# A change to a kernel

A Trainium2 kernel in Tile. Each change is traced through the code before it is run; then its result is given, and at the end why.

## The inputs

From the reference program:

~~~python
D_MODEL = 2048
BATCH = 1
SEQ = 512
DEPTH = 1
CHUNK = 64
D_RWKV = D_MODEL // 2
D_HGRN = D_MODEL - D_RWKV
RWKV_HEAD = 64
RWKV_HEADS = D_RWKV // RWKV_HEAD
DECAY_RANK = max(32, int(round(1.8 * D_RWKV ** 0.5 / 32)) * 32)
A_RANK = max(32, int(round(1.8 * D_RWKV ** 0.5 / 32)) * 32)
VRES_RANK = max(32, int(round(1.3 * D_RWKV ** 0.5 / 32)) * 32)
HGRN_EXPAND = 128
HGRN_HEADS = D_HGRN // HGRN_EXPAND
HGRN_HEAD_V = D_HGRN // HGRN_HEADS
RWKV_COLS = 4 * D_RWKV + DECAY_RANK + A_RANK
HGRN_COLS = 4 * D_HGRN
IN_COLS = RWKV_COLS + HGRN_COLS
ALPHA = (2 * DEPTH) ** 0.25
BETA = (8 * DEPTH) ** -0.25
LN_EPS = 1e-5
GN_EPS = 64e-5
RMS_EPS = 1e-5
LB_FLOOR = 1e-30
kernel_name = "rwkv7_hgrn2_parallel_deepnorm"
~~~

The reference program's inputs, by name, type and shape:

~~~text
x: float32 [1, 512, 2048]
w_in: float32 [1, 2048, 8320]
shift_mu: float32 [1, 4224]
w_decay0: float32 [1, 1024]
w_decay_up: float32 [1, 64, 1024]
a0: float32 [1, 1024]
a_up: float32 [1, 64, 1024]
k_k: float32 [1, 1024]
k_a: float32 [1, 1024]
r_k: float32 [1, 1024]
ln_x_w: float32 [1, 1024]
ln_x_b: float32 [1, 1024]
v_mix0: float32 [0, 1024]
v_mix_down: float32 [0, 1024, 32]
v_mix_up: float32 [0, 32, 1024]
lb_logits: float32 [1, 1024]
g_norm_w: float32 [1, 1024]
w_out: float32 [1, 2048, 2048]
ln_w: float32 [1, 2048]
ln_b: float32 [1, 2048]
~~~

## The kernel

This version passes the check below. Parts that the changes do not touch are left out, as marked.

~~~python
import math
import concourse.bass as bass
import concourse.tile as tile
from concourse import mybir
from concourse._compat import with_exitstack
F32 = mybir.dt.float32
F32R = mybir.dt.float32r
U8 = mybir.dt.uint8
AF = mybir.ActivationFunctionType
ALU = mybir.AluOpType
AX = mybir.AxisListType
PSUM = bass.MemoryType.PSUM
P = 128
T = 512
D = 2048
KT = D // P
DR = 1024
NPAIR = 8
NHEAD = 8
C = 64
NCH = T // C
LEVELS = (1, 2, 4, 8, 16)
DECAY = math.exp(-0.5)
ALPHA = 2.0 ** 0.25
LN_EPS = 1e-5
GN_EPS = 64e-5
RMS_EPS = 1e-5
HALF = 1024
PC_MU, PC_W0, PC_A0, PC_KK, PC_KA, PC_RK, PC_GW, PC_GB, PC_LB, PC_HW, NPC = (
    0, 33, 41, 49, 57, 65, 73, 81, 89, 97, 105)
def _order():
    o = [("w", 0)]
    for g in range(NPAIR // 2):
        for p in (2 * g, 2 * g + 1):
            o += [("k", p), ("r", p), ("v", p)]
            if g:
                o.append(("z", p - 2))
        o += [("q", 2 * g), ("f", 2 * g), ("q", 2 * g + 1), ("f", 2 * g + 1)]
        if g % 2 == 0:
            o.append(("i", g // 2))
        o += [("g", 2 * g), ("g", 2 * g + 1)]
    return o + [("z", NPAIR - 2), ("z", NPAIR - 1)]
SETS = {AF.Sigmoid: ("sigmoid",), AF.Tanh: ("exp", "sigmoid"), AF.Exp: ("exp",)}
class Plan:
    AFTER = {"pe": 0.2, "act": 0.145, "dve": 0.13, "pool": 0.06, "dma": 0.0, None: 0.1}
    TO_PE = 0.12
    LEAD = -0.35
    SLACK = 0.6
    EARLY = 0.5
    def __init__(self, room):
        self.clock = {"pe": 0.0, "dve": 0.0, "act": 0.0, "pool": 0.0, "dma": 0.0}
        self.table = None
        self.narrow = False
        self.queues = []
        self.ready, self.busy, self.banks = {}, {}, set()
        self.room = room
        self.slots = {tag: [(0, 0.0)] * n for tag, n in room.items()}
        self.count, self.used = 0, {}
    def start(self, e, op):
        t = 0.0
        for r in op.reads:
            t = max(t, self.seen(r, e))
            if r in self.banks:
                t = max(t, self.done(r, e))
        for w in op.writes:
            t = max(t, self.done(w, e))
        return t
    def done(self, name, e):
        x, by = self.busy.get(name, (0.0, e))
        return (0.0 if e == "pe" else x) if by == e else x + self.AFTER[by]
    def seen(self, name, e):
        x, by = self.ready.get(name, (-1.0, None))
        if by == e == "pe":
            return x
        return x + self.AFTER[by] + (self.TO_PE if e == "pe" else 0.0)
    def turn(self, narrow):
        return 0.0 if narrow == self.narrow else 0.1 if narrow else 0.25
    def best(self, op):
        c = []
        for e, cost, f in op.ways:
            if op.table and self.table not in op.table:
                cost += 1.3
            r = self.start(e, op)
            s = max(r, self.clock[e]) + (self.turn(op.narrow) if e == "pe" else 0.0)
            c.append((s + cost, s, r, e, f))
        return min(c, key=lambda x: x[0])
    def issue(self, op, way=None):
        end, s, r, e, f = way or self.best(op)
        f()
        if e == "pe":
            self.narrow = op.narrow
        if op.table and self.table not in op.table:
            self.table = op.table[0]
        self.clock[e] = end
# ... lines 95 to 100 left out
        for x in op.reads:
            if self.busy.get(x, (0.0, e))[0] <= end:
                self.busy[x] = (end, e)
    def fetched(self, tile, size):
        self.clock["dma"] = max(self.clock["dma"], self.clock["pe"]) + size * 128 / 360e3
        self.ready[tile.tensor.name] = (self.clock["dma"] + 2.0, "dma")
    def queue(self):
        self.queues.append([])
        return self.queues[-1]
    def add(self, queue, gen):
        queue.append([gen, None, False])
    def free(self, tag, n=1):
        return len(self.slots[tag]) >= n
    def step(self, th):
        now = self.clock["pe"]
        gen, item, held = th
# ... lines 117 to 136 left out
    def pump(self):
        moved = False
        for q in self.queues:
            while q and self.step(q[0]):
                moved = True
                if q[0][0] is None:
                    q.pop(0)
        return moved
    def until(self, test):
        idle = 0
        while not test():
            if self.pump():
                idle = 0
            else:
                self.clock["pe"] += 0.05
                idle += 1
                if idle > 4000:
                    raise RuntimeError("no thread can go on")
    def run(self, gen):
        for item in gen:
            if callable(item):
                self.until(item)
            else:
                self.issue(item)
class Op:
    def __init__(self, ways, reads, writes, table=None, narrow=False):
        def key(ap):
            return getattr(ap, "tensor", ap).name
        self.ways, self.table, self.narrow = ways, table, narrow
        self.reads, self.writes = [key(a) for a in reads], [key(a) for a in writes]
@with_exitstack
def mixer_kernel(ctx, tc, x_t, x_r, w_all, par, up, ln_wb, consts, hmask, out):
    nc = tc.nc
    pe, sc_e, dve, pool = nc.tensor, nc.scalar, nc.vector, nc.gpsimd
    cpool = ctx.enter_context(tc.tile_pool(name="cpool", bufs=1))
    spool = ctx.enter_context(tc.tile_pool(name="spool", bufs=1))
    ppool = ctx.enter_context(tc.tile_pool(name="ppool", bufs=1, space=PSUM))
    dpool = ctx.enter_context(tc.tile_pool(name="dpool", bufs=1, space=bass.MemoryType.DRAM))
    ctx.enter_context(tc.manual_schedule())
    uid = [0]
    def nm(s):
        uid[0] += 1
        return f"{s}{uid[0]}"
    PBUFS = {"main": 4, "acc": 2, "mix": 2}
    BUFS = {"t": 20, "q4": 6, "big": 1, "inv": 2, "ia": 1, "g": 4, "wr": 2, "wh": 3, "wl": 3, "pf": 1,
            "pc": 4, "up": 1, "uph": 1, "mv": 4, "rs": 8, "z": 6, "bt": 4, "bd": 4, "rt": 2, "sm": 2, "ksq": 2, "tot": 4, "nr": 2}
    plan = Plan({**BUFS, **PBUFS})
    tags = {}
    def st(tag, shape, dt=F32):
        return spool.tile(shape, dt, tag=tag, name=nm(tag), bufs=BUFS[tag])
    def take(tag, shape=(P, T), dt=F32):
        if not plan.free(tag):
            raise RuntimeError(f"no room: {tag}")
        slot = min(plan.slots[tag])
        plan.slots[tag].remove(slot)
        if tag in PBUFS:
            t = ppool.tile(list(shape), dt, tag=tag, name=nm(tag), bufs=PBUFS[tag])
            plan.banks.add(t.tensor.name)
        else:
            t = st(tag, list(shape), dt)
        name = t.tensor.name
        plan.busy[name] = (slot[1], None)
        tags[name] = tag
        return t
    def drop(*tiles):
        for t in tiles:
            name = t.tensor.name
            plan.slots[tags.pop(name)].append((plan.used.get(name, plan.count), plan.busy[name][0]))
    def room(**need):
        return lambda: all(plan.free(tag, n) for tag, n in need.items())
    def has(S, *names):
        return lambda: all(n in S for n in names)
    def landed(*tiles):
        names = [getattr(t, "tensor", t).name for t in tiles]
        def test():
            now = plan.clock["pe"] + plan.LEAD
            if not plan.free("mix") or min(plan.slots["mix"])[1] + 0.15 > now:
                return False
            return all(n in plan.ready and plan.seen(n, "pe") <= now for n in names)
        return test
    def size(ap):
        n = 1
        for s in ap.shape[1:]:
            n *= s
        return n
    def mm(o, l, r, start=True, stop=True, **kw):
        m, n = size(l), size(r)
        narrow = m < P or l.shape[0] < P
        if r.dtype == F32R:
            cost = n / 2400 + 0.0135
        elif narrow:
            cost = 0.025 if m <= 32 else 0.09 if m <= 64 else 0.16
        else:
            cost = n / 600 + 0.005
        return Op([("pe", cost, lambda: pe.matmul(o, l, r, start=start, stop=stop, **kw))], [l, r], [o],
                  narrow=narrow)
    def tr(o, i):
        return Op([("pe", 0.11, lambda: pe.transpose(o, i, ident))], [i], [o])
    def moved(o, i):
        return 0.1 if o.shape[0] < P else 0.0
    def act_way(o, i, f, scale=1.0, bias=0.0):
        cost = 0.09 + size(o) * 0.00085 + moved(o, i) + (0.06 if isinstance(scale, bass.AP) else 0.0)
        if f == AF.Copy:
            return "act", cost, lambda: sc_e.activation(o, i, f, scale=scale)
        return "act", cost, lambda: sc_e.activation(o, i, f, scale=scale, bias=bias)
    def act(o, i, f, scale=1.0, bias=0.0):
        return Op([act_way(o, i, f, scale, bias)], [i], [o], SETS.get(f))
    def dve_op(reads, o, f, n=None, per=0.00104, base=0.07):
        return Op([("dve", base + (n or size(o)) * per, f)], reads, [o])
    def tt(o, a, b, f=ALU.mult):
        return dve_op([a, b], o, lambda: dve.tensor_tensor(o, a, b, f),
                      base=0.16 if o.shape[0] < P and size(o) == C and o.tensor.name in tags else 0.07)
    def ts(o, a, s1, s2, f1, f2=None):
        if f2 is None:
            return dve_op([a], o, lambda: dve.tensor_scalar(o, a, s1, None, f1), per=0.0008)
        return dve_op([a], o, lambda: dve.tensor_scalar(o, a, s1, s2, f1, f2), per=0.0008)
    def stt(o, a, s, b, f1, f2):
        return dve_op([a, b], o, lambda: dve.scalar_tensor_tensor(o, a, s, b, f1, f2), per=0.00113,
                      base=0.085 if o.shape[0] == P else 0.25 if size(o) == C else 0.165)
    def red(o, i):
        return dve_op([i], o, lambda: dve.tensor_reduce(o, i, AX.X, ALU.add), size(i))
    def cpred(o, m, i):
        return dve_op([i], o, lambda: dve.copy_predicated(o, m, i))
    def dtr(o, i):
        return dve_op([i], o, lambda: dve.transpose(o, i), per=0.0019)
    def dve_tt_way(o, a, b, f=ALU.mult):
        return "dve", 0.08 + size(o) * 0.00105, lambda: dve.tensor_tensor(o, a, b, f)
    def pool_tt_way(o, a, b, f=ALU.mult):
        return "pool", 0.1 + size(o) * 0.0029, lambda: pool.tensor_tensor(o, a, b, f)
    def pool_tt(o, a, b, f):
        return Op([pool_tt_way(o, a, b, f)], [a, b], [o])
    def rsqrt(o, i):
        return Op([("pool", 0.25 + size(o) * 0.19,
                    lambda: pool.tensor_tensor(o, i, mhalf[:, : size(o)], ALU.pow))], [i], [o])
    def memset(o, v):
        return Op([("pool", 0.1, lambda: pool.memset(o, v))], [], [o])
    def copy(o, i, scale=1.0):
        if scale != 1.0:
            f = lambda: dve.tensor_scalar(o, i, scale, None, ALU.mult)
        else:
            f = lambda: dve.tensor_copy(o, i)
        return Op([act_way(o, i, AF.Copy, scale), ("dve", 0.075 + size(o) * 0.00105 + moved(o, i), f)], [i], [o])
    splits = plan.queue()
    evacs = plan.queue()
    def split(hi, lo, raw):
        yield act(hi, raw, AF.Copy)
        yield tt(lo, raw, hi.bitcast(F32), ALU.subtract)
    def wide(tag):
        return spool.tile([P, T], F32R, tag=tag, name=nm(tag), bufs=KT)
    xh, xl = [wide("xh") for _ in range(KT)], [wide("xl") for _ in range(KT)]
    raws, parts = {}, {}
    nload = w_all.shape[0]
    QT = HALF // 2
    def load(j):
        if j < nload:
            raws[j] = st("wr", [P, HALF])
            nc.sync.dma_start(raws[j], w_all[j])
            plan.fetched(raws[j], 4 * HALF)
    def ready(i, tags=("wh", "wl")):
        if i < 2 * nload and i not in parts:
            parts[i] = tuple(st(t, [P, QT], F32R) for t in tags)
            def run():
                yield from split(*parts[i], raws[i // 2][:, i % 2 * QT : i % 2 * QT + QT])
                if i % 2:
                    load(i // 2 + 2)
            plan.add(splits, run())
    def three(ps, lh, ll, rh, rl, first, last):
        n = size(rh)
        for i, (l, r) in enumerate(((lh, rh), (lh, rl), (ll, rh))):
            plan.clock["pe"] += n / 2400 + 0.0135 + plan.turn(False)
            plan.narrow = False
            pe.matmul(ps, l, r, start=first and i == 0, stop=last and i == 2)
            plan.pump()
        if last:
            plan.ready[ps.tensor.name] = plan.busy[ps.tensor.name] = (plan.clock["pe"], "pe")
    def by_now(t):
        n = t.tensor.name
        return n in plan.ready and plan.seen(n, "pe") <= plan.clock["pe"] + plan.LEAD
    def part(i, width):
        ready(i)
        hi, lo = parts[i]
        plan.until(lambda: by_now(lo))
        return (hi.rearrange("p (k c) -> p k c", c=width), lo.rearrange("p (k c) -> p k c", c=width))
    def main_ps(tags=("main",)):
        def test():
            now = plan.clock["pe"]
            return [t for t in tags if plan.free(t) and min(plan.slots[t])[1] + 0.15 <= now]
        plan.until(test)
        return take(min(test(), key=lambda t: min(plan.slots[t])[1]))
    def proj(u, hook=None):
        ps = main_ps()
        for j in range(4):
            if hook:
                hook(j)
            hi, lo = part(4 * u + j, P)
            for kk in range(4):
                if kk == 1:
                    ready(4 * u + j + 1)
                if kk == 2:
                    ready(4 * u + j + 2)
                k = 4 * j + kk
                three(ps, hi[:, kk], lo[:, kk], xh[k], xl[k], k == 0, k == KT - 1)
        return ps
    def rows(q, width, lh, ll, fin, order=range(KT), hook=None, tags=("main",), early=None):
        pss = []
        per = QT // width
        for j in range(KT // per):
            if hook:
                hook(j)
            hi, lo = part(q + j, width)
            for t in range(4):
                if j == 0:
                    pss.append(main_ps(tags)[:, :width])
                if early:
                    for i in early[j][t - 1 : t]:
                        ready(q + i, ("t", "t") if i in IN_T else ("wh", "wl"))
                elif 0 < t < 3:
                    ready(q + j + t)
                sl = slice(t * P, t * P + P)
                for kk in range(per):
                    n = j * per + kk
                    k = order[n]
                    three(pss[t], lh[k][:, sl], ll[k][:, sl], hi[:, kk], lo[:, kk], n == 0, n == KT - 1)
                if j == KT // per - 1:
                    fin(t, pss[t])
    nunit = [0]
    def unit(n=1):
        u = nunit[0]
        nunit[0] += n
        return u
    cst = cpool.tile([P, 3 * P + 32], F32, tag="cst", name="cst")
# ... lines 368 to 371 left out
    reset = cpool.tile([P, T], mybir.dt.bfloat16, tag="reset", name="reset")
    ones_r = cpool.tile([P, P], F32R, tag="ones_r", name="ones_r")
    hm = cpool.tile([P, 16 * len(LEVELS)], U8, tag="hm", name="hm")
    pr = cpool.tile([P, NPC], F32, tag="pr", name="pr")
    om = cpool.tile([P, 33], F32, tag="om", name="om")
    half = cpool.tile([P, 8, 8], F32, tag="half", name="half")
    mhalf = cpool.tile([P, 8], F32, tag="mhalf", name="mhalf")
    lw = cpool.tile([P, 6, 8], F32, tag="lw", name="lw")
    olb, lbm = lw[:, 4], lw[:, 5]
    HW0, HA0, HKA, HRK, HGW, HGB, HHW, HOKA = range(8)
    def hcol(i, p):
        return half[:, i, p : p + 1]
    def pcol(base, p):
        return pr[:, base + p : base + p + 1]
    def constants():
        raw = st("ksq", [P, T])[:, : 16 * len(LEVELS)]
        for t, a in ((pr, par), (cst, consts), (raw, hmask)):
            nc.sync.dma_start(t, a)
            plan.fetched(t, 4 * size(t))
        yield ts(om, pr[:, PC_MU : PC_MU + 33], -1.0, 1.0, ALU.mult, ALU.add)
        for i, c in enumerate((PC_W0, PC_A0, PC_KA, PC_RK, PC_GW, PC_GB, PC_HW)):
            yield ts(half[:, i], pr[:, c : c + 8], 0.5, None, ALU.mult)
        yield ts(half[:, HOKA], half[:, HKA], -1.0, 1.0, ALU.mult, ALU.add)
        yield memset(mhalf, -0.5)
        yield memset(reset, 1.0)
        yield memset(reset[:, ::C], 0.0)
        yield dve_op([raw], hm, lambda: dve.tensor_copy(hm, raw))
        yield act(ones_r, ones_blk, AF.Copy)
    def lower_bounds():
        l = pr[:, PC_LB : PC_LB + 8]
        yield tt(lw[:, 0], l, l, ALU.max)
        yield tt(lw[:, 1], l, lw[:, 0], ALU.subtract)
        yield act(lw[:, 1], lw[:, 1], AF.Exp)
        yield dve_op([lw], lw, lambda: dve.reciprocal(lw[:, 2], lw[:, 1]), 8)
        yield tt(lw[:, 2], lw[:, 2], lw[:, 1])
        yield tt(lw[:, 3], lw[:, 2], lw[:, 2], ALU.subtract)
        yield ts(lw[:, 4], lw[:, 3], -1.0, 1.0, ALU.mult, ALU.add)
        yield ts(lw[:, 5], lw[:, 3], 1e-30, None, ALU.max)
    def chunks(t):
        return t.rearrange("p (c s) -> p c s", s=C)
    asking = [NPAIR + NHEAD // 2]
    def evac_room(n=1):
        return lambda: plan.free("t", n + (4 if asking[0] else 0))
    def shift(ps, col, put):
        def run():
            yield evac_room()
            t = take("t")
            yield act(t, ps, AF.Identity, scale=om[:, col : col + 1])
            yield stt(t[:, 1:], ps[:, : T - 1], pcol(PC_MU, col), t[:, 1:], ALU.mult, ALU.add)
            drop(ps)
            put(t)
        plan.add(evacs, run())
    gated = [None] * KT
    SPILL = (0, 1, 2, 3, 4, 5, 8, 9, 10, 11, 12, 13)
    spill = dpool.tile([len(SPILL), P, T], F32, tag="spill", name="spill")
    def put_gated(k, g):
        gated[k] = g
        if k in SPILL:
            def run():
                yield lambda: by_now(g)
                nc.sync.dma_start(spill[SPILL.index(k)], g)
                drop(g)
            plan.add(stores, run())
    scores = {}
    ups = []
    def next_up():
        if len(ups) < NPAIR:
            upw = take("up", [P, 2, P])
            nc.sync.dma_start(upw, up[len(ups)])
            plan.fetched(upw, 8 * P)
            ups.append(upw)
# ... lines 443 to 446 left out
        yield room(t=3, q4=2, uph=1, pf=1, rs=1, ksq=1)
# ... lines 448 to 467 left out
        yield Op([act_way(sg, sg, AF.Identity, bias=1.0),
                  ("dve", 0.08 + T * 0.0008, lambda: dve.tensor_scalar(sg, sg, 1.0, None, ALU.add))], [sg], [sg])
# ... lines 470 to 475 left out
        yield act(kx2, k, AF.Identity, scale=pcol(PC_KK, p))
        yield landed(kx2)
        pss = take("mix")
# ... lines 479 to 483 left out
        rs = take("rs", [P, 8])
# ... lines 485 to 489 left out
        yield act(sg, sg, AF.Exp, scale=DECAY / 2)
# ... lines 491 to 537 left out
        yield room(ksq=2)
# ... lines 539 to 542 left out
        yield mm(psb, ones_r, rh, stop=False)
        yield mm(psb, ones_r, rl, start=False)
# ... lines 545 to 548 left out
    def rwkv_invert(sc):
        yield room(inv=2)
# ... lines 551 to 569 left out
        yt = tmp[32:64].rearrange("p (i f) -> p i f", f=32)
        def quarters(prod):
            yield landed(sc, tmp)
            pt = take("mix")
            pq = pt.rearrange("p (i f) -> p i f", f=32)
            for j in range(8):
                for g in range(4):
                    yield mm(pq[32 * g : 32 * g + 32, j], *prod(8 * g + j))
            return pt, [pq[32 * g : 32 * g + 32, :8] for g in range(4)]
# ... lines 579 to 587 left out
    def rwkv_scan(S, half, sc):
        yield has(S, "v")
        yield room(z=3, bt=2, bd=2, rt=1)
# ... lines 591 to 594 left out
        bank = {}
        def both(c, of):
            i = half * 16 + 2 * c
            return sc[:, of, i : i + 2].rearrange("p h t -> p (h t)")
        def block(ps, h, o=0):
            return ps[hc[h], o + h * 64 : o + h * 64 + 64]
        def turn(c):
            pb = bank[c] = take("mix")
            yield tr(pb[:, :P], bk[:, c])
            if c % 2 == 0:
                yield tr(pb[:, P : 2 * P], v[:, c * C : (c + 2) * C])
        def turned(c):
            pb = bank.pop(c)
            if c % 2 == 0:
                for j in range(2):
                    yield copy(zs[(c + j) % 3][64:128], pb[64 * j : 64 * j + 64, P : 2 * P])
            yield copy(bts[c % 2], pb[:, :P])
            drop(pb)
        def from_v(c, ps, o):
            yield mm(ps[:, o : o + P], both(c, 0), zs[c % 3])
# ... lines 615 to 621 left out
        ps = take("mix")
# ... lines 623 to 684 left out
        yield room(sm=1, ksq=1)
# ... lines 686 to 698 left out
        yield room(g=1, ksq=1)
# ... lines 700 to 706 left out
        yield act(sz, z, AF.Tanh, scale=0.5)
# ... lines 708 to 717 left out
        done = []
        def run(S, half):
            yield from rwkv_scan(S, half, sc)
            done.append(half)
            if len(done) == 2:
                drop(sc)
            plan.add(finishes, rwkv_finish(S, 2 * grp + half))
        for half in range(2):
            plan.add(scans[half], run(SS[half], half))
    def tiles(t):
        return t.rearrange("p (c t) -> p c t", t=P)
    def hgrn_heads(SS, h0):
        yield lambda: all(has(S, "f", "q")() for S in SS)
        yield room(q4=2, tot=4, nr=2)
# ... lines 732 to 739 left out
        def blocks32(ps, n, k, moving):
            for b in range(16):
                c, g = b // 4, slice(b % 4 * 32, b % 4 * 32 + 32)
                yield mm(ps[g, c * n : c * n + n], k[:, b * 32 : b * 32 + 32], moving(b))
        def merge(near, m, w, scores):
            yield cpred(near.rearrange("p c (b two w) -> p c b two w", two=2, w=w)[:, :, :, 1],
                        hm[:, m * 16 : m * 16 + 16].rearrange("p (b w) -> p b w", w=w)[
                            :, None].to_broadcast([P, 4, 16 // w, w]),
                        scores.rearrange("p c (b w) -> p c b w", w=w))
        yield landed(*ks, *qqs)
        ps = take("mix")
        pss = [ps[:, 192 * i : 192 * i + 192] for i in range(2)]
# ... lines 752 to 815 left out
    def hgrn_out(S, h, q, k, dt_, dg, tot, tots):
        yield room(g=1)
# ... lines 818 to 820 left out
        ps = take("mix")
# ... lines 822 to 826 left out
        yield room(rs=1)
# ... lines 828 to 830 left out
        ps = take("mix")
# ... lines 832 to 846 left out
        rs = take("rs", [P, 8])[:, :4]
# ... lines 848 to 857 left out
        yield has(S, "g")
        yield stt(g, pn, hcol(HHW, h), S["g"], ALU.mult, ALU.mult)
        drop(S["g"], pn, o2)
        put_gated(8 + h, g)
    def silu2(ps, put):
        def run():
            yield evac_room()
            t = take("t")
            yield act(t, ps, AF.Tanh, scale=0.5)
            yield stt(t, t, 1.0, ps, ALU.add, ALU.mult)
            drop(ps)
            put(t)
        plan.add(evacs, run())
    def gates(ps, h, put):
        def run():
            yield evac_room(2)
            f, k = take("t"), take("t")
            yield act(f, ps, AF.Sigmoid)
            yield act(k, ps, AF.Sigmoid, scale=-1.0)
            drop(ps)
            yield ts(f, f, olb[:, h : h + 1], lbm[:, h : h + 1], ALU.mult, ALU.add)
            yield ts(k, k, olb[:, h : h + 1], None, ALU.mult)
            put(f, k)
        plan.add(evacs, run())
    scans = [plan.queue(), plan.queue()]
    groups, finishes, preps = plan.queue(), plan.queue(), plan.queue()
    heads, stores = plan.queue(), plan.queue()
    u0, u1 = unit(), unit()
    zero, warm = take("q4", [P, P]), take("mix", [P, P])
    WARM, T0 = 9, 4.0
    dve.memset(zero, 0.0)
    for _ in range(WARM):
        pe.matmul(warm, zero, zero)
    plan.clock["pe"] = T0
    plan.busy[warm.tensor.name] = (T0, "pe")
    drop(zero, warm)
    def first(q, tag):
        if q >= 4:
            raw = take("g")
        elif q % 2 == 0:
            raws[q // 2] = st("wr", [P, HALF])
            raw = raws[q // 2][:, :QT]
        else:
            raw = raws[q // 2][:, QT:]
        src = w_all[q // 2, :, q % 2 * QT : q % 2 * QT + QT]
        def bring(c0, c1):
            nc.sync.dma_start(raw[:, c0:c1], src[:, c0:c1])
            plan.fetched(raw, 4 * (c1 - c0))
            def run():
                if q not in parts:
                    parts[q] = tuple(st(t, [P, QT], F32R) for t in ((tag, tag) if tag else ("wh", "wl")))
                hi, lo = parts[q]
                yield from split(hi[:, c0:c1], lo[:, c0:c1], raw[:, c0:c1])
                if c1 < QT:
                    return
                if q >= 4:
                    drop(raw)
                elif q % 2:
                    load(2 * u1 + 2 + q // 2)
            return run
        return bring
    def token(k):
        raw = take("t")
        nc.sync.dma_start(raw, x_t[:, k])
        plan.fetched(raw, 4 * T)
        def run():
            yield from split(xh[k], xl[k], raw)
            drop(raw)
        return run
    plan.clock["dma"] = 0.7
    arrive = []
    def fetch(k):
        a = []
        if k % 4 == 0:
            w0, w1 = first(4 * u0 + k // 4, None), first(4 * u1 + k // 4, "q4")
        if k == 0:
            a = [w0(0, P), token(k), w1(0, P), w0(P, QT), w1(P, QT)]
        elif k % 4 == 0:
            a = [w0(0, QT), token(k), w1(0, QT)]
        else:
            a = [token(k)]
        arrive.append(a)
    for k in range(12):
        fetch(k)
    ps0, ps1 = main_ps(), main_ps()
    queued = 0
    for k in range(KT):
        while queued < min(k + 5, KT):
            for run in arrive[queued]:
                plan.add(splits, run())
            queued += 1
        if 2 <= k < 6:
            plan.until(room(t=1))
            fetch(k + 10)
        if k == 6:
            plan.add(evacs, constants())
        if k >= 13:
            ready(4 * u1 + k - 9)
        qs = (4 * u0 + k // 4, 4 * u1 + k // 4)
        plan.until(lambda: by_now(xl[k]) and all(q in parts and by_now(parts[q][1]) for q in qs))
        for ps, q in zip((ps0, ps1), qs):
            hi, lo = (a.rearrange("p (k c) -> p k c", c=P) for a in parts[q])
            three(ps, hi[:, k % 4], lo[:, k % 4], xh[k], xl[k], k == 0, k == KT - 1)
    wah, aah, wlo, alo = (cpool.tile([P, T], F32R, tag=n, name=n) for n in ("wah", "aah", "wlo", "alo"))
    W = {}
    def put_wa(t):
        def run():
            f = take("t")
            lo, hi = slice(0, 64), slice(64, 128)
            yield act(f[lo], t[lo], AF.Tanh)
            yield act(f[hi], t[lo], AF.Tanh)
            yield act(wah, f, AF.Copy)
            yield memset(wlo[hi].bitcast(F32), 0.0)
            yield memset(alo[lo].bitcast(F32), 0.0)
            yield tt(wlo[lo], f[lo], wah[lo].bitcast(F32), ALU.subtract)
            yield copy(t[lo], t[hi])
            yield act(aah, t, AF.Copy)
            yield tt(alo[hi], t[hi], aah[hi].bitcast(F32), ALU.subtract)
            drop(t, f)
            W["wa"] = True
            yield from lower_bounds()
        plan.add(evacs, run())
    shift(ps0, 32, put_wa)
    gh, gl = [None] * KT, [None] * KT
    korder = list(range(6)) + list(range(8, 14)) + [14, 6, 15, 7]
    asked, whole = [], []
    def reload(n):
        while len(asked) < min(n, KT):
            k = korder[len(asked)]
            asked.append(k)
            if k in SPILL:
                plan.until(lambda: gated[k] is not None and plan.free("t", 1))
                gated[k] = take("t")
                nc.sync.dma_start(gated[k], spill[SPILL.index(k)])
                plan.fetched(gated[k], 4 * T)
    def split_gated(n):
        while len(whole) < min(n, KT):
            k = korder[len(whole)]
            reload(len(whole) + 5)
            plan.until(lambda: gated[k] is not None)
            gh[k], gl[k] = wide("xh"), wide("xl")
            plan.run(split(gh[k], gl[k], gated[k]))
            drop(gated[k])
            whole.append(k)
    def begin_out(j):
        reload(4)
        if j:
            split_gated(j)
    col0 = {"r": 0, "k": 8, "v": 16, "z": 24}
    SS = [{} for p in range(NPAIR)]
    HS = [{} for _ in range(NHEAD)]
    for name, j in _order()[1:]:
        if name == "i":
            ia = []
            def used(ia=ia):
                ia.append(None)
                if len(ia) == 5:
                    drop(ia[0])
            def fin(t, ps, ia=ia, j=j, used=used):
                def run():
                    if t == 0:
                        yield room(ia=1)
                        ia.append(take("ia", [P, 4, T]))
                    yield copy(ia[0][:, t], ps)
                    drop(ps)
                    if t == 3:
                        for S in HS[4 * j : 4 * j + 4]:
                            S.update(i=ia[0], used=used)
                plan.add(evacs, run())
            rows(4 * unit(4), T, xh, xl, fin)
            continue
        if name == "k":
# ... lines 1030 to 1033 left out
            if j % 2 == 0:
                plan.add(heads, hgrn_heads(HS[j : j + 2], j))
        if (name, j) == ("k", 0):
            ps = ps1
        else:
            ps = proj(unit(), begin_out if (name, j) == ("z", NPAIR - 1) else None)
        if name in col0:
            shift(ps, col0[name] + j, lambda t, S=SS[j], n=name: S.__setitem__(n, t))
        elif name == "f":
            gates(ps, j, lambda f, k, S=HS[j]: S.update(f=f, k=k))
        else:
            silu2(ps, lambda t, S=HS[j], n=name: S.__setitem__(n, t))
    sums, earlies, norms = plan.queue(), plan.queue(), plan.queue()
    stats = cpool.tile([P, 4, 5, 6], F32, tag="stats", name="stats")
    ys = [[None] * 4 for _ in range(4)]
    yt = []
    lnw = []
    POOL_COLS = (768, 640, 512, 512)
    blocks = [(0, 512), (512, 512), (1024, 512), (1536, 256), (1792, 256)]
    def keyed(op, reads, writes):
        op.reads, op.writes = reads, writes
        return op
    def cuts(c0, c1):
        return [(max(c0, d * T), min(c1, d * T + T)) for d in range(4) if max(c0, d * T) < min(c1, d * T + T)]
    def y_keys(t, c0, c1):
        return [f"y{t}_{c}" for c in range(c0 // 64, c1 // 64)]
    def premultiply(t, c0, c1):
        c0 = max(c0, POOL_COLS[t])
        if c0 < c1:
            y, w = ys[t][c0 // T][:, c0 % T : (c1 - 1) % T + 1], lnw[0][:, 0, c0:c1]
            k = y_keys(t, c0, c1)
            yield keyed(Op([dve_tt_way(y, y, w), pool_tt_way(y, y, w)], [], []), k, k)
    def finish(t):
        mv, rs = take("mv", [P, 4]), take("rs", [P, 1])
        k_st, k_mv, k_v, k_n, k_r, k_m = ([f"{n}{t}"] for n in ("stat", "mean", "var", "neg", "rstd", "bias"))
        yield keyed(Op([("dve", 0.1, lambda: dve.bn_aggr(mv[:, 0:2], stats[:, t]))], [], []), k_st, k_mv + k_v)
        yield keyed(ts(mv[:, 1:2], mv[:, 1:2], LN_EPS, None, ALU.add), k_v, k_v)
        yield keyed(ts(mv[:, 2:3], mv[:, 0:1], -1.0, None, ALU.mult), k_mv, k_n)
        yield keyed(rsqrt(rs, mv[:, 1:2]), k_v, k_r)
        def columns(c0, c1):
            y = ys[t][c0 // T][:, c0 % T : (c1 - 1) % T + 1]
            return y, lnw[0][:, 0, c0:c1], lnw[0][:, 1, c0:c1], out[t * P : t * P + P, c0:c1], y_keys(t, c0, c1)
        def early():
            yield keyed(pool_tt(mv[:, 3:4], mv[:, 2:3], rs, ALU.mult), k_n + k_r, k_m)
            for c0, c1 in cuts(0, POOL_COLS[t]):
                y, w, b, o, k = columns(c0, c1)
                n = c1 - c0
                yield keyed(Op([("act", 0.28 + n * 0.00083, lambda: sc_e.activation(
                    y, y, AF.Identity, scale=rs, bias=mv[:, 3:4]))], [], []), k + k_r + k_m, k)
                yield keyed(pool_tt(y, y, w, ALU.mult), k, k)
                yield keyed(pool_tt(y, y, b, ALU.add), k, k)
                nc.sync.dma_start(o, y)
        def late():
            cols = [columns(*c) for c in cuts(POOL_COLS[t], D)]
            yield from premultiply(t, *last_cols)
            for i in range(len(cols) + 1):
                if i < len(cols):
                    y, w, b, o, k = cols[i]
                    yield keyed(stt(y, w, mv[:, 2:3], y, ALU.mult, ALU.add), k + k_n, k)
                if i:
                    y, w, b, o, k = cols[i - 1]
                    yield keyed(stt(y, y, rs, b, ALU.mult, ALU.add), k + k_r, k)
                    nc.scalar.dma_start(o, y)
        plan.add(earlies, early())
        plan.add(norms, late())
    last_cols = (blocks[4][0], D)
    def row_out(t, b, ps, xr, last=True):
        c0, n = blocks[b]
        d, o = c0 // T, c0 % T
        if o == 0:
            ys[t][d] = yt[4 * t + d]
        y = ys[t][d][:, o : o + n]
        k = y_keys(t, c0, c0 + n)
        def run():
            yield keyed(stt(y, xr[:, o : o + n], ALPHA, ps, ALU.mult, ALU.add),
                        [xr.tensor.name, ps.tensor.name], k + [y.tensor.name])
            drop(ps)
            if last:
                drop(xr)
            plan.add(sums, rest())
            if b == 4:
                plan.add(sums, finish(t))
        def rest():
            yield keyed(Op([("dve", 0.07 + n * 0.00105, lambda: dve.bn_stats(stats[:, t, b], y))], [], []),
                        k, [f"stat{t}"])
            if b < 4:
                yield from premultiply(t, c0, c0 + n)
        plan.add(evacs, run())
    def residual(t, c0, n):
        xr = take("g")
        nc.sync.dma_start(xr, x_r[t, :, c0 : c0 + n])
        plan.fetched(xr, 4 * n)
        return xr
    xrs = {}
    def fin(t, ps, b):
        c0, n = blocks[b]
        if b == 0 and t == 0:
            for i in range(8):
                y2 = take("q4" if i < 6 else "inv", [P, 2, T])
                yt.extend((y2[:, 0], y2[:, 1]))
        row_out(t, b, ps, xrs[t], n == T)
    def ahead(j, b):
        if b == 0:
            split_gated(j + 2)
            if j == 8:
                plan.until(room(big=1))
                lnw.append(take("big", [P, 2, D]))
                nc.sync.dma_start(lnw[0], ln_wb[None].to_broadcast([P, 2, D]))
                plan.fetched(lnw[0], 8 * D)
        c0, n = blocks[b]
        t = j - (KT // 2 if n == T else 0) - 3
        if 0 <= t < 4:
            plan.until(room(g=1))
            xrs[t] = residual(t, c0, T)
    IN_T = (3, 4, 8, 9, 10, 11, 12, 13)
    early = ((2, 3, 4), (5,), (6,), (7, 8), (9, 10), (11, 12), (13, 14), (15,))
    for b in range(4):
        w = blocks[b][1]
        rows(4 * unit(w // P), w, gh, gl, lambda t, ps, b=b: fin(t, ps, b), korder, lambda j, b=b: ahead(j, b),
             ("main", "acc", "mix") if b else ("main",), early if b == 3 else None)
    last = 4 * unit(2)
    for t in range(4):
        sl = slice(t * P, t * P + P)
        ps = main_ps(("main", "acc", "mix"))[:, :256]
        for n, k in enumerate(korder):
            hi, lo = part(last + n // 2, 256)
            three(ps, gh[k][:, sl], gl[k][:, sl], hi[:, n % 2], lo[:, n % 2], n == 0, n == KT - 1)
        row_out(t, 4, ps, xrs[t])
    plan.until(lambda: not any(plan.queues))
def _layout(inputs):
    import numpy as np
    f = {k: np.asarray(v) for k, v in inputs.items()}
    x = f["x"][0]
    x_t = np.ascontiguousarray(x.T.reshape(KT, P, T).transpose(1, 0, 2))
    x_r = np.ascontiguousarray(x.reshape(4, P, D))
    w, wo = f["w_in"][0], f["w_out"][0]
    hg = 4 * DR + P
    units = []
    def cols(m, c0, n, per):
        a = m[:, c0 : c0 + n].reshape(KT // per, per, P, n).transpose(0, 2, 1, 3)
        units.append(a.reshape(KT // per, P, per * n))
    first = {"w": 4 * DR, "r": 0, "k": DR, "v": 2 * DR, "z": 3 * DR,
             "q": hg, "f": hg + DR, "i": hg + 2 * DR, "g": hg + 3 * DR}
    for name, j in _order():
        n = T if name == "i" else P
        cols(w, first[name] + j * n, n, HALF // n)
    k_order = list(range(6)) + list(range(8, 14)) + [14, 6, 15, 7]
    wo = wo.reshape(KT, P, D)[k_order].reshape(D, D)
    for d in range(3):
        cols(wo, d * T, T, 2)
    for d in (1536, 1792):
        cols(wo, d, 256, 4)
    w_all = np.concatenate(units, 0)
    def ch(a):
        return a.reshape(-1, P).T
    par = np.concatenate(
        [ch(f["shift_mu"][0])]
        + [ch(f[n][0]) for n in ("w_decay0", "a0", "k_k", "k_a", "r_k", "ln_x_w", "ln_x_b",
                                 "lb_logits", "g_norm_w")], 1)
    wu, au = (f[n][0].reshape(64, NPAIR, P).transpose(1, 0, 2) for n in ("w_decay_up", "a_up"))
    up = np.stack([np.concatenate([a, a], 1) for a in (wu, au)], 2)
    ln_wb = np.stack([f["ln_w"][0], f["ln_b"][0]], 0)
    e = np.arange(P)
    ident = np.eye(P, dtype=np.float32)
    blk = e[:, None] // 64 == e[None, :] // 64
    s, t = e[:, None] % 64, e[None, :] % 64
    strict = (s < t).astype(np.float32)
    m = np.where(e[None, :] < 64, np.where(e[:, None] < 64, -strict, strict), (s <= t))
    eye32 = e[:, None] % 32 == np.arange(32)
    consts = np.concatenate([ident, blk, m, eye32], 1).astype(np.float32)
    hm = []
    for b in LEVELS:
        odd = np.arange(32).reshape(-1, 2, b)[:, 1].reshape(-1)
        hm.append((e[:, None] % 32 // b == odd[None, :] // b - 1).astype(np.float32))
    hm = np.concatenate(hm, 1)
    arrs = dict(x_t=x_t, x_r=x_r, w_all=w_all, par=par, up=up, ln_wb=ln_wb, consts=consts, hmask=hm)
    return {k: np.ascontiguousarray(v) for k, v in arrs.items()}
def kernel(**inputs):
    import numpy as np
    import concourse.bacc as bacc
    from concourse.bass_utils import run_bass_kernel_spmd
    arrays = _layout(inputs)
    nc = bacc.Bacc("TRN2", target_bir_lowering=False, num_devices=1, dynamic_dma_scratch_size=1024)
    args = [
        nc.dram_tensor(n, a.shape, mybir.dt.from_np(a.dtype), kind="ExternalInput").ap()
        for n, a in arrays.items()
    ]
    out = nc.dram_tensor("out", (T, D), F32, kind="ExternalOutput").ap()
    with tile.TileContext(nc) as tc:
        mixer_kernel(tc, *args, out)
    r = run_bass_kernel_spmd(nc, [arrays], core_ids=[0])
    return np.asarray(r.results[0]["out"]).reshape(1, T, D)
~~~

## The check

Each version is built for the chip and then run in the instruction-level simulator with its race detector on. The run must end, and the outputs must be finite and agree with the reference within bounds. A version can fail by a data race, a semaphore race, a deadlock, NaN or inf, wrong values, a read of memory that it has not written, or a refusal by the build. The simulator fills memory that was never written with NaN and refuses most reads of bytes that still belong to an earlier tile. Tile gives a tile its slot at its first write; tiles of one tag take their slots in the order in which the code first writes them, while other ready work may be reordered; a deadlock over slots is found when the kernel is built.

## Change 1, to the kernel above

~~~diff
--- before.py
+++ after.py
@@ -40,6 +40,9 @@
             o.append(("i", g // 2))
         o += [("g", 2 * g), ("g", 2 * g + 1)]
     return o + [("z", NPAIR - 2), ("z", NPAIR - 1)]
+def _last_quarters():
+    o = [(d, n) for n in range(13) for d in (2, 3)]
+    return o + [(2, 13), (2, 14), (2, 15), (3, 13), (3, 14), (3, 15)]
 SETS = {AF.Sigmoid: ("sigmoid",), AF.Tanh: ("exp", "sigmoid"), AF.Exp: ("exp",)}
 class Plan:
     AFTER = {"pe": 0.2, "act": 0.145, "dve": 0.13, "pool": 0.06, "dma": 0.0, None: 0.1}
@@ -292,11 +295,13 @@
             raws[j] = st("wr", [P, HALF])
             nc.sync.dma_start(raws[j], w_all[j])
             plan.fetched(raws[j], 4 * HALF)
-    def ready(i, tags=("wh", "wl")):
+    whole_parts = set()
+    def ready(i, home=None):
         if i < 2 * nload and i not in parts:
-            parts[i] = tuple(st(t, [P, QT], F32R) for t in tags)
+            parts[i] = home() if home else tuple(st(t, [P, QT], F32R) for t in ("wh", "wl"))
             def run():
                 yield from split(*parts[i], raws[i // 2][:, i % 2 * QT : i % 2 * QT + QT])
+                whole_parts.add(i)
                 if i % 2:
                     load(i // 2 + 2)
             plan.add(splits, run())
@@ -315,7 +320,7 @@
     def part(i, width):
         ready(i)
         hi, lo = parts[i]
-        plan.until(lambda: by_now(lo))
+        plan.until(lambda: i in whole_parts and by_now(lo))
         return (hi.rearrange("p (k c) -> p k c", c=width), lo.rearrange("p (k c) -> p k c", c=width))
     def main_ps(tags=("main",)):
         def test():
@@ -337,7 +342,7 @@
                 k = 4 * j + kk
                 three(ps, hi[:, kk], lo[:, kk], xh[k], xl[k], k == 0, k == KT - 1)
         return ps
-    def rows(q, width, lh, ll, fin, order=range(KT), hook=None, tags=("main",), early=None):
+    def rows(q, width, lh, ll, fin, order=range(KT), hook=None, tags=("main",)):
         pss = []
         per = QT // width
         for j in range(KT // per):
@@ -347,10 +352,7 @@
             for t in range(4):
                 if j == 0:
                     pss.append(main_ps(tags)[:, :width])
-                if early:
-                    for i in early[j][t - 1 : t]:
-                        ready(q + i, ("t", "t") if i in IN_T else ("wh", "wl"))
-                elif 0 < t < 3:
+                if 0 < t < 3:
                     ready(q + j + t)
                 sl = slice(t * P, t * P + P)
                 for kk in range(per):
@@ -906,6 +908,7 @@
             def run():
                 if q not in parts:
                     parts[q] = tuple(st(t, [P, QT], F32R) for t in ((tag, tag) if tag else ("wh", "wl")))
+                    whole_parts.add(q)
                 hi, lo = parts[q]
                 yield from split(hi[:, c0:c1], lo[:, c0:c1], raw[:, c0:c1])
                 if c1 < QT:
@@ -1043,122 +1046,155 @@
             gates(ps, j, lambda f, k, S=HS[j]: S.update(f=f, k=k))
         else:
             silu2(ps, lambda t, S=HS[j], n=name: S.__setitem__(n, t))
-    sums, earlies, norms = plan.queue(), plan.queue(), plan.queue()
-    stats = cpool.tile([P, 4, 5, 6], F32, tag="stats", name="stats")
+    sums, norms = plan.queue(), plan.queue()
+    stats = cpool.tile([P, 4, 4, 6], F32, tag="stats", name="stats")
     ys = [[None] * 4 for _ in range(4)]
     yt = []
     lnw = []
-    POOL_COLS = (768, 640, 512, 512)
-    blocks = [(0, 512), (512, 512), (1024, 512), (1536, 256), (1792, 256)]
     def keyed(op, reads, writes):
         op.reads, op.writes = reads, writes
         return op
-    def cuts(c0, c1):
-        return [(max(c0, d * T), min(c1, d * T + T)) for d in range(4) if max(c0, d * T) < min(c1, d * T + T)]
     def y_keys(t, c0, c1):
         return [f"y{t}_{c}" for c in range(c0 // 64, c1 // 64)]
-    def premultiply(t, c0, c1):
-        c0 = max(c0, POOL_COLS[t])
-        if c0 < c1:
-            y, w = ys[t][c0 // T][:, c0 % T : (c1 - 1) % T + 1], lnw[0][:, 0, c0:c1]
-            k = y_keys(t, c0, c1)
-            yield keyed(Op([dve_tt_way(y, y, w), pool_tt_way(y, y, w)], [], []), k, k)
+    def premultiply(t, d):
+        if t == 3 and d < AHEAD:
+            k = y_keys(t, d * T, d * T + T)
+            yield keyed(tt(ys[t][d], ys[t][d], lnw[0][:, 0, d * T : d * T + T]), k, k)
+    AHEAD = 2
     def finish(t):
         mv, rs = take("mv", [P, 4]), take("rs", [P, 1])
         k_st, k_mv, k_v, k_n, k_r, k_m = ([f"{n}{t}"] for n in ("stat", "mean", "var", "neg", "rstd", "bias"))
-        yield keyed(Op([("dve", 0.1, lambda: dve.bn_aggr(mv[:, 0:2], stats[:, t]))], [], []), k_st, k_mv + k_v)
-        yield keyed(ts(mv[:, 1:2], mv[:, 1:2], LN_EPS, None, ALU.add), k_v, k_v)
-        yield keyed(ts(mv[:, 2:3], mv[:, 0:1], -1.0, None, ALU.mult), k_mv, k_n)
+        def columns(d):
+            c0, c1 = d * T, d * T + T
+            return (ys[t][d], lnw[0][:, 0, c0:c1], lnw[0][:, 1, c0:c1], out[t * P : t * P + P, c0:c1],
+                    y_keys(t, c0, c1))
+        def small(op, reads, writes):
+            op.ways = [("dve", 0.07, op.ways[0][2])]
+            return keyed(op, reads, writes)
+        yield keyed(Op([("dve", 0.29, lambda: dve.bn_aggr(mv[:, 0:2], stats[:, t]))], [], []), k_st, k_mv + k_v)
+        yield small(ts(mv[:, 1:2], mv[:, 1:2], LN_EPS, None, ALU.add), k_v, k_v)
         yield keyed(rsqrt(rs, mv[:, 1:2]), k_v, k_r)
-        def columns(c0, c1):
-            y = ys[t][c0 // T][:, c0 % T : (c1 - 1) % T + 1]
-            return y, lnw[0][:, 0, c0:c1], lnw[0][:, 1, c0:c1], out[t * P : t * P + P, c0:c1], y_keys(t, c0, c1)
-        def early():
-            yield keyed(pool_tt(mv[:, 3:4], mv[:, 2:3], rs, ALU.mult), k_n + k_r, k_m)
-            for c0, c1 in cuts(0, POOL_COLS[t]):
-                y, w, b, o, k = columns(c0, c1)
-                n = c1 - c0
-                yield keyed(Op([("act", 0.28 + n * 0.00083, lambda: sc_e.activation(
-                    y, y, AF.Identity, scale=rs, bias=mv[:, 3:4]))], [], []), k + k_r + k_m, k)
-                yield keyed(pool_tt(y, y, w, ALU.mult), k, k)
-                yield keyed(pool_tt(y, y, b, ALU.add), k, k)
-                nc.sync.dma_start(o, y)
-        def late():
-            cols = [columns(*c) for c in cuts(POOL_COLS[t], D)]
-            yield from premultiply(t, *last_cols)
-            for i in range(len(cols) + 1):
-                if i < len(cols):
-                    y, w, b, o, k = cols[i]
-                    yield keyed(stt(y, w, mv[:, 2:3], y, ALU.mult, ALU.add), k + k_n, k)
-                if i:
-                    y, w, b, o, k = cols[i - 1]
-                    yield keyed(stt(y, y, rs, b, ALU.mult, ALU.add), k + k_r, k)
-                    nc.scalar.dma_start(o, y)
-        plan.add(earlies, early())
-        plan.add(norms, late())
-    last_cols = (blocks[4][0], D)
-    def row_out(t, b, ps, xr, last=True):
-        c0, n = blocks[b]
-        d, o = c0 // T, c0 % T
-        if o == 0:
-            ys[t][d] = yt[4 * t + d]
-        y = ys[t][d][:, o : o + n]
-        k = y_keys(t, c0, c0 + n)
+        first = [d for d in range(4) if t == 3 and d < AHEAD]
+        rest = [d for d in range(4) if d not in first]
+        if first:
+            yield small(ts(mv[:, 2:3], mv[:, 0:1], -1.0, None, ALU.mult), k_mv, k_n)
+        def less_mean(d):
+            y, w, b, o, k = columns(d)
+            return keyed(stt(y, w, mv[:, 2:3], y, ALU.mult, ALU.add), k + k_n, k)
+        def weighted(d):
+            y, w, b, o, k = columns(d)
+            return keyed(tt(y, y, w), k, k)
+        def last(d):
+            y, w, b, o, k = columns(d)
+            if d in first:
+                yield keyed(stt(y, y, rs, b, ALU.mult, ALU.add), k + k_r, k)
+            else:
+                yield keyed(tt(y, y, b, ALU.add), k, k)
+            nc.sync.dma_start(o, y)
+        def norm():
+            for d in first:
+                yield less_mean(d)
+            ahead = []
+            for d in first + rest:
+                if d in rest:
+                    yield lambda: f"scaled{t}_{d}" in done
+                    yield weighted(d)
+                ahead.append(d)
+                if len(ahead) > 1:
+                    yield from last(ahead.pop(0))
+            yield from last(ahead.pop(0))
+        plan.add(norms, norm())
+        yield small(stt(mv[:, 3:4], mv[:, 0:1], -1.0, rs, ALU.mult, ALU.mult), k_mv + k_r, k_m)
+        for d in rest:
+            y, w, b, o, k = columns(d)
+            yield keyed(Op([("act", 0.6, lambda y=y: sc_e.activation(
+                y, y, AF.Identity, scale=rs, bias=mv[:, 3:4]))], [], []), k + k_r + k_m, k)
+            done.add(f"scaled{t}_{d}")
+    done = set()
+    def row_out(t, d, ps):
+        y = ys[t][d] = yt[4 * t + d]
+        xr = xrs[t]
+        k = y_keys(t, d * T, d * T + T)
         def run():
-            yield keyed(stt(y, xr[:, o : o + n], ALPHA, ps, ALU.mult, ALU.add),
-                        [xr.tensor.name, ps.tensor.name], k + [y.tensor.name])
-            drop(ps)
-            if last:
-                drop(xr)
+            yield keyed(stt(y, xr, ALPHA, ps, ALU.mult, ALU.add), [xr.tensor.name, ps.tensor.name], k + [y.tensor.name])
+            drop(ps, xr)
             plan.add(sums, rest())
-            if b == 4:
-                plan.add(sums, finish(t))
         def rest():
-            yield keyed(Op([("dve", 0.07 + n * 0.00105, lambda: dve.bn_stats(stats[:, t, b], y))], [], []),
+            yield keyed(Op([("dve", 0.07 + T * 0.00105, lambda: dve.bn_stats(stats[:, t, d], y))], [], []),
                         k, [f"stat{t}"])
-            if b < 4:
-                yield from premultiply(t, c0, c0 + n)
+            if d == 3:
+                yield from finish(t)
+            else:
+                yield from premultiply(t, d)
         plan.add(evacs, run())
-    def residual(t, c0, n):
-        xr = take("g")
-        nc.sync.dma_start(xr, x_r[t, :, c0 : c0 + n])
-        plan.fetched(xr, 4 * n)
-        return xr
     xrs = {}
-    def fin(t, ps, b):
-        c0, n = blocks[b]
-        if b == 0 and t == 0:
+    def residual(t, d):
+        plan.until(room(g=1))
+        xrs[t] = take("g")
+        nc.sync.dma_start(xrs[t], x_r[t, :, d * T : d * T + T])
+        plan.fetched(xrs[t], 4 * T)
+    def fin(t, ps, d):
+        if d == 0 and t == 0:
             for i in range(8):
                 y2 = take("q4" if i < 6 else "inv", [P, 2, T])
                 yt.extend((y2[:, 0], y2[:, 1]))
-        row_out(t, b, ps, xrs[t], n == T)
-    def ahead(j, b):
-        if b == 0:
+        row_out(t, d, ps)
+    def ahead(j, d):
+        if d == 0:
             split_gated(j + 2)
             if j == 8:
                 plan.until(room(big=1))
                 lnw.append(take("big", [P, 2, D]))
                 nc.sync.dma_start(lnw[0], ln_wb[None].to_broadcast([P, 2, D]))
                 plan.fetched(lnw[0], 8 * D)
-        c0, n = blocks[b]
-        t = j - (KT // 2 if n == T else 0) - 3
-        if 0 <= t < 4:
-            plan.until(room(g=1))
-            xrs[t] = residual(t, c0, T)
-    IN_T = (3, 4, 8, 9, 10, 11, 12, 13)
-    early = ((2, 3, 4), (5,), (6,), (7, 8), (9, 10), (11, 12), (13, 14), (15,))
-    for b in range(4):
-        w = blocks[b][1]
-        rows(4 * unit(w // P), w, gh, gl, lambda t, ps, b=b: fin(t, ps, b), korder, lambda j, b=b: ahead(j, b),
-             ("main", "acc", "mix") if b else ("main",), early if b == 3 else None)
-    last = 4 * unit(2)
+        if 0 <= j - KT // 2 - 3 < 4:
+            residual(j - KT // 2 - 3, d)
+    banks = ("main", "acc", "mix")
+    for d in range(2):
+        rows(4 * unit(4), T, gh, gl, lambda t, ps, d=d: fin(t, ps, d), korder, lambda j, d=d: ahead(j, d),
+             banks if d else banks[:1])
+    q0 = 4 * unit(8)
+    seq = _last_quarters()
+    homes = {}
+    def home(n):
+        if n < 10:
+            return lambda: tuple(take("t", (P, QT), F32R) for _ in range(2))
+        if n == 10:
+            return lambda: tuple(take("ksq", (P, QT), F32R) for _ in range(2))
+        if n < 13:
+            def both():
+                if not homes:
+                    homes["ia"] = take("ia", (P, 4, QT), F32R)
+                return homes["ia"][:, 2 * (n - 11)], homes["ia"][:, 2 * (n - 11) + 1]
+            return both
+    def quarters(upto):
+        for i in range(min(upto, len(seq))):
+            d, n = seq[i]
+            ready(q0 + i, home(n) if d == 3 else None)
+    pss = []
+    for j in range(KT):
+        ahead(j, 2)
+        hi, lo = part(q0 + seq.index((2, j)), T)
+        for t in range(4):
+            if j == 0:
+                pss.append(main_ps(banks))
+            if 0 < t < 3:
+                quarters(seq.index((2, j + t)) + 1 if j + t < KT else seq.index((3, j + t - 3)) + 1)
+            sl = slice(t * P, t * P + P)
+            three(pss[t], gh[korder[j]][:, sl], gl[korder[j]][:, sl], hi, lo, j == 0, j == KT - 1)
+            if j == KT - 1:
+                fin(t, pss[t], 2)
     for t in range(4):
         sl = slice(t * P, t * P + P)
-        ps = main_ps(("main", "acc", "mix"))[:, :256]
+        ps = main_ps(banks)
         for n, k in enumerate(korder):
-            hi, lo = part(last + n // 2, 256)
-            three(ps, gh[k][:, sl], gl[k][:, sl], hi[:, n % 2], lo[:, n % 2], n == 0, n == KT - 1)
-        row_out(t, 4, ps, xrs[t])
+            if t == 0 and n == 1:
+                quarters(len(seq))
+            if n == 4:
+                residual(t, 3)
+            hi, lo = part(q0 + seq.index((3, n)), T)
+            three(ps, gh[k][:, sl], gl[k][:, sl], hi, lo, n == 0, n == KT - 1)
+        row_out(t, 3, ps)
     plan.until(lambda: not any(plan.queues))
 def _layout(inputs):
     import numpy as np
@@ -1179,10 +1215,10 @@
         cols(w, first[name] + j * n, n, HALF // n)
     k_order = list(range(6)) + list(range(8, 14)) + [14, 6, 15, 7]
     wo = wo.reshape(KT, P, D)[k_order].reshape(D, D)
-    for d in range(3):
+    for d in range(2):
         cols(wo, d * T, T, 2)
-    for d in (1536, 1792):
-        cols(wo, d, 256, 4)
+    last = [wo[n * P : n * P + P, d * T : d * T + T] for d, n in _last_quarters()]
+    units.append(np.stack([np.concatenate(last[i : i + 2], 1) for i in range(0, len(last), 2)]))
     w_all = np.concatenate(units, 0)
     def ch(a):
         return a.reshape(-1, P).T
~~~

### Trace

1. The hunks in the diff's order.
 - `_last_quarters()` gives an order of 32 (d, n) pairs.
 - `ready(i, home=None)` replaces `tags`. `whole_parts` records quarters whose split has been issued, and `part` also tests it.
 - `rows` loses `early` and always calls `ready(q + j + t)` for t = 1, 2.
 - `first` adds to `whole_parts`.
 - The output tail: four 512-wide blocks in place of five, `stats` [P,4,4,6], new `finish`, `row_out`, `residual`, `fin` and `ahead`.
 - Blocks 0 and 1 go through `rows`. Blocks 2 and 3 share one stream of quarters. Block 3's homes by `home(n)` are tag `t` (n < 10), `ksq` (n = 10), `ia` (n = 11, 12), and otherwise `wh`/`wl`.
 - `_layout` packs the last 16 loads in the `_last_quarters` order.

2. Does the layout agree with the indices? `_last_quarters` has 13·2 + 6 = 32 entries. Pairs of [128,512] joined on axis 1 give 16 arrays of [128,1024], which is HALF wide. Blocks 0 and 1 use `unit(4)`: 16 quarters, 8 loads each. Then `q0 = 4 * unit(8)` covers 32 quarters, 16 loads. The rows of `wo` are already permuted by `k_order`, and the kernel reads `gh[korder[n]]` against row block n. The index agreement closes with `seq.index((2, j))` and `seq.index((3, n))`.

3. Raw loads. `load(i // 2 + 2)` follows the split of an odd quarter, and `splits` is one FIFO. `ready` is called with rising i, in `quarters` too, so `raws[i // 2]` exists by the time of the split. This closes.

4. `whole_parts`. The quarters (3,11) and (3,12) lie in one `ia` tile, so `by_now(lo)` alone would answer for the whole tensor. `whole_parts.add(i)` comes after both split operations are issued, and `part` requires it. For the first units, `first` adds q at creation, and the unit loop tests `parts` itself. This closes.

5. Which quarters does `rows` make ready at the end of block d = 1? There `per = QT // width` = 1, so j runs 0..15 and q = q0 − 16.
 - j = 0: t = 1 readies q+1, t = 2 readies q+2.
 - j = 7: q+8 and q+9.
 - j = 15: t = 1 calls `ready(q + 16)`, which is q0, and t = 2 calls `ready(q + 17)`, which is q0+1.
 The guard `i < 2 * nload` lets both through. `seq[0]` = (2,0) and `seq[1]` = (3,0). No `home` is given, so both take `st(t, [P, QT], F32R) for t in ("wh", "wl")`. The later `ready(q0 + 1, home(0))` does nothing, because q0+1 is already in `parts`. So (3,0) lies in `wh`/`wl`, not in `t`.

6. What does that do in block d = 2? At j = 0, t = 1 readies (2,1) in `wh`. At t = 2, `quarters(5)` readies (3,1) in `t` and (2,2) in `wh`. With `BUFS["wh"]` = 3, the live tiles are (2,0), (3,0), (2,1), and (2,2) is the fourth. Is that already a cycle? The write of (2,2) needs the slot of (2,0), whose last readers are the matmuls of t = 2 and 3 at j = 0. Those need only (2,0) and PSUM banks that DVE frees, so PE can go on. At a middle trip, j = 7, (2,9) waits for (2,7) likewise. It is a narrower pipeline of two slots; no cycle follows here.

7. Block d = 3. Its loop is `for t in range(4)` outside `for n, k in enumerate(korder)`. Every quarter (3,n) is therefore read in t = 0, 1, 2 and 3, and none may be released before the t = 3 pass. All 16 must live at once: `t` 10 pairs, `ksq` one, `ia` two, `wh`/`wl` three; that sum fits only if (3,0) is in `t`. By step 5 the actual holders of `wh` are (3,0), (3,13), (3,14) and (3,15): four tiles in 3 slots. `wl` has the same four.

8. The order at the end. At j = 14, t = 2, j+t = 16 readies up to (3,13). At j = 15, t = 2 readies (3,14). In d = 3, `if t == 0 and n == 1: quarters(len(seq))` readies (3,15). Its first write is `act(hi, raw, AF.Copy)` and needs a `wh` slot. The d = 2 tiles release, and (3,13) and (3,14) take those slots. Beside (3,0), all three are then held.

9. Can one be released before (3,15) is written? The last reads of (3,0), (3,13) and (3,14) are in the pass t = 3. The pass t = 0 at n = 15 reads (3,15) before them on the tensor queue. The Trainium skill's page on TensorE says matmuls start and complete in program order, so t = 3 cannot overtake on the chip. The kernel also issues under `manual_schedule()`, and the accumulation of t = 0 is unfinished. The write of (3,15) waits for t = 3, and t = 3 follows the matmul that waits for (3,15). That is a cycle. The Plan does not see it: `st` for `wh` has no `plan.free` test, so tracing runs on and the slot allocation meets it.

10. Does some `take` raise first? By d = 2 the gated tiles of tag `t` are dropped in `split_gated`, complete at j = 14 of d = 0. Nine pairs make 18 of 20 slots. `ksq` needs 2 of 2, after the tail's earlier users are done. `ia` is dropped by `used`. `g` is guarded by `plan.until(room(g=1))`. Nothing printed raises.

11. Operands. `hi` from `part(..., T)` is [128,1,512], passed without `[:, 0]` to `three`. The output is [128,512]; both have 512 free elements and F32R, within one bank. The Trainium skill does not say whether a builder compares ranks, so a refusal over the unit axis cannot be excluded.

12. The norm tail. `bn_stats` writes `stats[:, t, d]` for all four d. `finish` follows in `rest` at d = 3. `done` exists before `finish` runs. `weighted` waits on `scaled{t}_{d}`, added after the activation is issued; the tile accesses give the dependency. For t = 3, d < 2 is premultiplied, then `less_mean`, then times `rs` plus `b`: w(y − mean)·rstd + b. The others go through scale `rs` and bias −mean·rstd, times w, plus b. Both are correct.

13. Weighing. Certain on every issue order that keeps the PE order: four resident tiles in the three slots of `wh` (and `wl`), because `rows` readies q0+1 with no home. The unit axis of step 11 is only possible. The forecast is a deadlock over slots, found at the build.

Verdict before the run: it deadlocks (chance of passing: 6 in 100).

### Result

The version deadlocked.

~~~text
DeadlockException: Deadlock detected!
Tile wh1750_10406 (needed by I-10409, InstActivation from kernel.py::243) is waiting for a slot of tag 'wh' of pool 'spool' (bufs=3); all of that tag's slots are held by wh1670_10036, wh1745_10372, wh1747_10390.
If the tiles on a line above must be live at the same time, raise bufs= for their tag or give some of them another tag.
  line 1258, in kernel: with tile.TileContext(nc) as tc:
~~~

## Trying a fix

Steps 5 and 7 to 9 found this. wh1750_10406 is (3,15), waiting to be written by I-10409; wh1670_10036 is (3,0), which rows readied without a home, and wh1745_10372 and wh1747_10390 are (3,13) and (3,14). Putting (2,1) second in the stream leaves (3,0) to home(0).

~~~diff
--- before.py
+++ after.py
@@ -42,5 +42,5 @@
     return o + [("z", NPAIR - 2), ("z", NPAIR - 1)]
 def _last_quarters():
-    o = [(d, n) for n in range(13) for d in (2, 3)]
+    o = [(2, 0)] + [q for n in range(12) for q in ((2, n + 1), (3, n))] + [(3, 12)]
     return o + [(2, 13), (2, 14), (2, 15), (3, 13), (3, 14), (3, 15)]
 SETS = {AF.Sigmoid: ("sigmoid",), AF.Tanh: ("exp", "sigmoid"), AF.Exp: ("exp",)}
~~~

The order still has 32 entries in 16 loads, and `_layout` and the kernel share it. The two quarters that `rows` readies ahead become (2,0) and (2,1), which block 2 releases. Block 3 then keeps exactly three pairs in `wh` and `wl`. The new risk is tag `t`: ten pairs need all 20 slots, where 18 sufficed before, so one undropped tile in a left-out line would raise. A hidden fault in the norm tail is less likely. Chance of passing: 82 in 100.

The patched version passed the check.

The run confirms the cure in the check; nothing was run on a chip. It also shows that the 20 slots of tag `t` were free for the ten pairs, which left-out lines had kept open. The patch gives up preparing (3,0) during block 1 and leaves `t` no spare slot. No second faulty place shows, though `ready` still ignores a `home` without a word once a quarter is in `parts`.

## Why change 1 failed

The deciding rule, from the code and the message: tiles of one tag that must be live at once may not exceed its `bufs`, and a prefetch past the end of a loop decides the home of whatever it reaches first. With t outside n, every quarter of block 3 is such a tile.

The kernel before the change had the same prefetch, but it reached a block that ran in `rows`, with t inside j, which released those quarters. Its own t-outer block kept six quarters in `t` and two in `wh`/`wl`.

On a chip. The build stops while the instructions are being ordered, so no program exists and nothing reaches a chip.

The trace in hindsight. Steps 5, 7, 8 and 9 decided it, and they hold. Step 11 errs in one dtype: the output bank from `main_ps` is F32, the default of `take`, and only the operands are F32R; nothing turned on it. Its doubt about the unit axis is settled for this check: the patched version hands `three` the same operands. Step 10 rested partly on left-out lines for `ia`, since no call of `used` is printed; the patched version took its `ia` tile and passed. Step 12 is untouched by the deadlock; the patched version has the same tail and agrees with the reference.

To carry over. When a reordering of streamed quarters gives some of them special homes, check which indices an earlier loop's prefetch reaches past its end without that home, and count the tiles that then stay live per tag against bufs.
